# A change to a kernel

A Trainium2 kernel in Tile. Each change is traced through the code before it is run; then its result is given, and at the end why.

## The inputs

From the reference program:

~~~python
D_MODEL = 1024
BATCH = 1
SEQ = 256
DEPTH = 4
CTX_LEN = 256
GRID_W = 64
N_MIXERS = 3
CHUNK = 128
N_RET = (DEPTH + 2) // 3
N_MLSTM = (DEPTH + 1) // 3
N_RWKV = DEPTH // 3
RET_HEADS = 4
RET_DK = D_MODEL // RET_HEADS
RET_QK = RET_HEADS * RET_DK
RET_V = 2 * D_MODEL
RET_DV = RET_V // RET_HEADS
RET_IN = 2 * RET_QK + 2 * RET_V
ROPE_BASE = 10000.0
MLSTM_INNER = 2 * D_MODEL
MLSTM_HEADS = 4
MLSTM_DH = MLSTM_INNER // MLSTM_HEADS
QKV_BLOCK = 4
N_QKV_BLOCKS = MLSTM_INNER // QKV_BLOCK
MLSTM_CONV = 3
RWKV_N = 64
RWKV_HEADS = D_MODEL // RWKV_N
RWKV_DECAY_LORA = 64
RWKV_A_LORA = 64
DEEPNORM_ALPHA = (2.0 * DEPTH) ** 0.25
DEEPNORM_BETA = (8.0 * DEPTH) ** -0.25
LN_EPS = 1e-5
HEAD_NORM_EPS = 1e-6
RWKV_GN_EPS = 64e-5
kernel_name = "hybrid_retnet_mlstm_rwkv7_deepnorm_dit"
~~~

The reference program's inputs, by name, type and shape:

~~~text
x: float32 [1, 256, 1024]
c: float32 [1, 1024]
ctx: float32 [1, 256, 1024]
c_ctx: float32 [1024]
ada_w: float32 [4, 1024, 3072]
ada_b: float32 [4, 3072]
ln_g: float32 [4, 1024]
ln_b: float32 [4, 1024]
ret_w_in: float32 [2, 1024, 6144]
ret_decay: float32 [2, 2, 4]
ret_w_out: float32 [2, 2048, 1024]
ml_w_in: float32 [1, 1024, 4096]
ml_conv_w: float32 [1, 3, 2048]
ml_conv_b: float32 [1, 2048]
ml_w_qkv: float32 [1, 3, 512, 4, 4]
ml_gate_w: float32 [1, 2, 6144, 8]
ml_gate_b: float32 [1, 2, 8]
ml_skip: float32 [1, 2048]
ml_gn_g: float32 [1, 2048]
ml_w_out: float32 [1, 2048, 1024]
rk_mix: float32 [1, 6, 1024]
rk_w_rkvg: float32 [1, 4, 1024, 1024]
rk_w0: float32 [1, 2, 1024]
rk_w1: float32 [1, 2, 1024, 64]
rk_w2: float32 [1, 2, 64, 1024]
rk_a0: float32 [1, 2, 1024]
rk_a1: float32 [1, 2, 1024, 64]
rk_a2: float32 [1, 2, 64, 1024]
rk_k_k: float32 [1, 1024]
rk_k_a: float32 [1, 1024]
rk_r_k: float32 [1, 16, 64]
rk_gn_g: float32 [1, 1024]
rk_gn_b: float32 [1, 1024]
rk_w_out: float32 [1, 1024, 1024]
~~~

## The kernel

This version passes the check below. Parts that the changes do not touch are left out, as marked.

~~~python
from contextlib import ExitStack
import numpy as np
import concourse.bass as bass
import concourse.tile as tile
from concourse import mybir
F32 = mybir.dt.float32
F32R = mybir.dt.float32r
PSUM = bass.MemoryType.PSUM
DRAM = bass.MemoryType.DRAM
ACT = mybir.ActivationFunctionType
OP = mybir.AluOpType
D = 1024
KT = D // 128
T = 512
HALF = 256
ALPHA = (2.0 * 4) ** 0.25
LN_EPS = 1e-5
HEAD_EPS = 1e-6
GN_EPS = 64e-5
CTX, LAT = 0, 1
QSLOTS = dict(q=6, lnsq=2, lnt=2)
FILL = (1,1,0,1,0,1)
STN, FPM = 12, 2
LNV = (0, 1, 4)
S1, S2, GSTEP = 1, 2, 4
CS, AKN, GN, WN, RBN, KBN = 8, 8, 4, 4, 5, 2
ENG = (0, 0, 1, 1, 1, 0, 0, 0)
SC = 6
GG = 0
ORDER = "P G H I J M T-1"
CS2 = {"th": 2}
RET_SLOTS = dict(v=(8, "vh vl qh sg"), z=(5, "zl"), colb=(1, "colb"), m=(3, "mself mtmp"), p=(1, "p32"), s=(29, ""), lnpart=(1, "lnpart"))
RK_SLOTS = dict(x=(16, "xh xl"), s=(6, ""), kk=(4, "kkt"))
ADA3 = 0, 0, 0, 0, 0, 0, 1, 6
REST = 12, 3, 0, 0
REST_W, XM, XB = (2, 3, 3), 2, 16
ML_SLOTS = dict(x=(8, "xc"), sd=(6, "sd sq gq gc"), dm=(3, "dm gwt"), s=(15, ""), w=(4, "xmr W"), wqk=(1, "wqkh lss"), v=(9, "vh vl xcs szt"), wv=(1, "wv"), junk=(1, "junk"))
def f(ap):
    return ap.bitcast(F32)
class Norm:
    def __init__(self, net, i, st):
        self.net, self.i, self.st = net, i, st
        self.x = [net.X[k][:, st * HALF:st * HALF + HALF] for k in range(KT)]
        g, b = net.lng[:, i, :], net.lnb[:, i, :]
        self.s, self.b = g, b
        nc = net.nc
        if i < net.nl - 1:
            cs = self.cs = net.q("lncs", 4 * KT).rearrange("p (a k) -> p a k", a=4)
            s1, sh = net.mods[i + 1][:, 8:16, st], net.mods[i + 1][:, 0:8, st]
            nc.gpsimd.tensor_tensor(out=cs[:, 0], in0=g, in1=s1, op=OP.mult)
            nc.gpsimd.tensor_tensor(out=cs[:, 1], in0=b, in1=s1, op=OP.mult)
            nc.gpsimd.tensor_tensor(out=cs[:, 1], in0=cs[:, 1], in1=sh, op=OP.add)
            nc.gpsimd.tensor_scalar(out=cs[:, 2], in0=g, scalar1=ALPHA, scalar2=None, op0=OP.mult)
            nc.gpsimd.tensor_scalar(out=cs[:, 3], in0=b, scalar1=ALPHA, scalar2=None, op0=OP.mult)
            self.s, self.b = cs[:, 0], cs[:, 1]
    def add(self, c):
        net, nc, x = self.net, self.net.nc, self.x[c]
        if c == 0:
            ps = net.pt("ps", HALF)
            nc.tensor.matmul(ps, net.ones, x, start=True, stop=True)
            self.m0 = net.q("lnm0")
            nc.scalar.activation(self.m0, ps, ACT.Copy, scale=1.0 / 128)
            self.sums = net.pt("ps")
        nc.vector.tensor_tensor(out=x, in0=x, in1=self.m0, op=OP.subtract)
        q = net.q("lnsq")
        nc.scalar.activation(q, x, ACT.Square)
        j = c % 4
        for n, src in enumerate((x, q)):
            nc.tensor.matmul(self.sums[32 * j:32 * j + 32, n * HALF:n * HALF + HALF], net.ones[:, 0:32], src,
                             start=c < 4 and n == 0, stop=c >= 4 and n == 1, tile_position=(0, 32 * j))
    def stats(self):
        net, nc, i, st = self.net, self.net.nc, self.i, self.st
        col = net.pq.tile([128, 6], F32, tag="lncol", bufs=2, name="lncol")
        dm, v, rs = col[:, 0:2], col[:, 4:6], col[:, 2:4]
        part, pc = net.t("lnpart"), net.pt("ps", 4)
        nc.scalar.activation(part, self.sums, ACT.Copy, scale=1.0 / 32)
        for n in range(4):
            nc.tensor.matmul(pc[:, n:n + 1], part[:, n * 128:n * 128 + 128], net.ones[:, 0:1], start=True, stop=True)
        nc.scalar.activation(col[:, 0:4], pc, ACT.Copy, scale=1.0 / D)
        nc.vector.tensor_tensor(out=v, in0=dm, in1=dm, op=OP.mult)
        nc.vector.scalar_tensor_tensor(out=v, in0=rs, scalar=LN_EPS, in1=v, op0=OP.add, op1=OP.subtract)
        net.rsqrt(rs, v)
        ps = net.rows(col[:, 0:4], T)
        self.dm, self.rs = net.q("lndm"), net.q("lnrs")
        nc.scalar.activation(self.dm, ps[:, 0:HALF], ACT.Copy)
        nc.scalar.activation(self.rs, ps[:, HALF:T], ACT.Copy)
    def finish(self):
        net, nc, i, st, x = self.net, self.net.nc, self.i, self.st, self.x
        sl = slice(st * HALF, st * HALF + HALF)
        for k in range(KT):
# ... lines 91 to 94 left out
            if i == net.nl - 1:
                o = net.q("lno")
                nc.scalar.activation(o, t, ACT.Identity, bias=b)
                nc.sync.dma_start(net.out["outT" if st == LAT else "outC"][k * 128:k * 128 + 128, :], o)
            elif i == 1:
                nc.scalar.activation(net.h32[:, k, sl], t, ACT.Identity, bias=b)
            else:
                nc.scalar.activation(net.hH[k][:, sl], t, ACT.Identity, bias=b)
                nc.vector.scalar_tensor_tensor(out=net.hL[k][:, sl], in0=t, scalar=b, in1=f(net.hH[k][:, sl]), op0=OP.add, op1=OP.subtract)
        if i < net.nl - 1:
            net.late.append(self)
    def late(self):
        nc = self.net.nc
        for k in range(KT):
            x = self.x[k]
            nc.gpsimd.tensor_tensor(out=x, in0=x, in1=self.rs, op=OP.mult)
            nc.gpsimd.tensor_scalar(out=x, in0=x, scalar1=self.cs[:, 2, k:k + 1], scalar2=self.cs[:, 3, k:k + 1], op0=OP.mult, op1=OP.add)
class Net:
    def __init__(self, es, tc, a, out, nlayers=4):
# ... lines 114 to 120 left out
        self.slots = None
        self.open_pw("a")
        self.psum = self.pool(es, "psum", 2, space=PSUM)
        self.open_po("a")
        c = lambda name, *shape: self.const.tile([128, *shape], F32, name=name)
# ... lines 126 to 134 left out
        nc.sync.dma_start(self.csil, a["cs"])
        nc.sync.dma_start(self.adab, a["adab"])
        nc.vector.memset(self.ones, 1.0)
        nc.vector.memset(self.nhalf, -0.5)
        nc.vector.memset(self.lneps, LN_EPS)
        nc.vector.memset(self.hdeps, HEAD_EPS)
        nc.scalar.activation(self.csil, self.csil, ACT.Silu)
        self.X = [self.px.tile([128, T], F32, tag=f"x{k}", name=f"x{k}") for k in range(KT)]
        self.new_h()
        self.mods, self.first = {}, None
        self.fill, self.late = [], []
    def rsqrt(self, out, x):
        self.nc.gpsimd.tensor_tensor(out=out, in0=x, in1=self.nhalf[:, 0:x.shape[-1]], op=OP.pow)
    def pool(self, es, name, bufs, **kw):
        return es.enter_context(self.tc.tile_pool(name=name, bufs=bufs, **kw))
    def filler(self, n=0):
        if self.fill and FILL[n]:
            self.ada(*self.fill.pop(0))
    def run_late(self):
        for ln in self.late:
            ln.late()
        self.late = []
    def open_pw(self, name, bufs=(3, 4, 4)):
        self.pw_bufs = bufs
        self.pw_es = ExitStack()
        self.pw = self.pool(self.pw_es, "pw" + name, 3, side="right")
    def open_po(self, name):
        self.po_es = ExitStack()
        self.po = self.pool(self.po_es, "po" + name, 4, space=PSUM)
    def open_slots(self, es, name, groups):
        self.groups = {n: (tag, bufs) for tag, (bufs, names) in groups.items() for n in names.split() + [""] * (tag == "s")}
        self.slots = self.pool(es, name, 1)
    def t(self, name, dt=F32, n=512):
        tag, bufs = self.groups.get(name) or self.groups[""]
        t = self.slots.tile([128, 512], dt, tag=tag, bufs=bufs, name=name)
        return t if n == 512 else t[:, 0:n]
    def q(self, name, n=HALF):
        tag = name if name in QSLOTS else "q"
        t = self.pq.tile([128, HALF], F32, tag=tag, bufs=QSLOTS[tag], name=name)
        return t if n == HALF else t[:, 0:n]
    def new_h(self, i=0):
        if i == 2:
            self.h32 = self.ph.tile([128, KT, 512], F32, tag="A", name="h32")
            return
        self.hA = self.ph.tile([128, KT, 512], F32R, tag="A", name="hA")
        self.hB = self.ph.tile([128, KT, 512], F32R, tag="B", name="hB")
        self.hH = [self.hA[:, k] for k in range(KT)]
        self.hL = [self.hB[:, k] for k in range(KT)]
    def pt(self, tag, n=512):
        pool = self.po if tag == "po" else self.psum
        t = pool.tile([128, 512], F32, tag=tag, name=tag)
        return t if n == 512 else t[:, 0:n]
    def raw(self, src, n):
        t = self.pw.tile([128, 1024], F32, tag="wraw", bufs=self.pw_bufs[0], name="wraw")
        self.nc.sync.dma_start(t.rearrange("p (k n) -> p k n", n=n), src)
        return t
    def split(self, t, n):
        nc = self.nc
        h = self.pw.tile([128, 1024], F32R, tag="wh", bufs=self.pw_bufs[1], name="wh")
        l = self.pw.tile([128, 1024], F32R, tag="wl", bufs=self.pw_bufs[2], name="wl")
        nc.scalar.activation(h, t, ACT.Copy)
        nc.vector.tensor_tensor(out=l, in0=t, in1=f(h), op=OP.subtract)
        r = lambda x: x.rearrange("p (k n) -> p k n", n=n)
        return r(h), r(l)
    def unit(self, w, n0, n=256, lo=0, hi=None):
        src = w[:, n0:n0 + n].rearrange("(k p) n -> p k n", p=128)
        out = []
        g = 1024 // n
        for k0 in range(lo, hi or src.shape[1], g):
            h, l = self.split(self.raw(src[:, k0:k0 + g], n), n)
            out += [(h[:, k], l[:, k]) for k in range(g)]
        return out
    def mm3(self, ps, lhs, rhs, start=True, stop=True):
        mm = self.nc.tensor.matmul
        mm(ps, lhs[0], rhs[0], start=start, stop=False)
        mm(ps, lhs[0], rhs[1], start=False, stop=False)
        mm(ps, lhs[1], rhs[0], start=False, stop=stop)
    def proj(self, w, c, lo, hi):
        ps = self.pt("pp", hi - lo)
        s = slice(c * 128, c * 128 + 128)
        for k in range(KT):
            self.mm3(ps, (w[k][0][:, s], w[k][1][:, s]), (self.hH[k][:, lo:hi], self.hL[k][:, lo:hi]), k == 0, k == KT - 1)
        return ps
    def first_proj(self, jobs, by_k=False, po=4):
        out = [self.pt("po" if n < po else "pp", T - lo) for n, (_, _, lo) in enumerate(jobs)]
        if by_k:
# ... lines 221 to 233 left out
    def halves(self, src, h, l):
        self.nc.scalar.activation(h, src, ACT.Copy)
        self.nc.vector.tensor_tensor(out=l, in0=src, in1=f(h), op=OP.subtract)
        return h, l
    def ada(self, i, pieces, nb=4, slots=None):
        nc = self.nc
        if i not in self.mods:
            self.mods[i] = self.const.tile([128, 24, 2], F32, name=f"mod{i}")
# ... lines 242 to 259 left out
    def shift(self, i, k, st):
        return self.mods[i][:, k, st:st + 1]
    def scale1(self, i, k, st):
        return self.mods[i][:, 8 + k, st:st + 1]
    def gate(self, i, k, st):
        return self.mods[i][:, 16 + k, st:st + 1]
    def make_h(self, i, k, st, src, s, b):
        nc = self.nc
        sl = slice(st * HALF, st * HALF + HALF)
        out = self.h32[:, k, sl] if i == 2 else self.q("hfull")
        nc.vector.tensor_scalar(out=out, in0=src, scalar1=s, scalar2=b, op0=OP.mult, op1=OP.add)
        if i != 2:
            h, l = self.hH[k][:, sl], self.hL[k][:, sl]
            nc.scalar.activation(h, out, ACT.Copy)
            (nc.gpsimd if k % 2 else nc.vector).tensor_tensor(out=l, in0=out, in1=f(h), op=OP.subtract)
    def start(self):
        nc = self.nc
        units = self.first = [[], []]
        with ExitStack() as es:
            ps = self.pool(es, "st", 1, side="right")
            def raw(src, n):
                t = ps.tile([128, 1024], F32, tag="raw", bufs=STN, name="raw")
                nc.sync.dma_start(t.rearrange("p (k n) -> p k n", n=n), src)
                return t
# ... lines 284 to 296 left out
    def add_out(self, i, c, st, ps):
        sl = slice(st * HALF, st * HALF + HALF)
        x = self.X[c][:, sl]
        self.nc.vector.scalar_tensor_tensor(out=x, in0=ps, scalar=self.gate(i, c, st), in1=x, op0=OP.mult, op1=OP.add)
    def out_rows(self, i, w, r0, z, lo0, streams):
        units = [self.unit(w[r0:r0 + 512], u * 256) for u in range(4)]
        last = r0 + 512 == w.shape[0]
        if last and i + 1 < self.nl:
            self.new_h(i + 1)
        norms = []
        groups = [(st,) for st in streams] if last or len(streams) == 1 else [streams]
        for g in groups:
            lo, hi = g[0] * HALF, g[-1] * HALF + HALF
            ln = Norm(self, i, g[0]) if last else None
            for c in range(KT):
                s = slice(c % 2 * 128, c % 2 * 128 + 128)
                ps = self.pt("pp", hi - lo)
                for k in range(4):
                    wh, wl = units[c // 2][k]
                    zs = slice(lo - lo0, hi - lo0)
                    self.mm3(ps, (wh[:, s], wl[:, s]), (z[k][0][:, zs], z[k][1][:, zs]), k == 0, k == 3)
                for st in g:
                    o = st * HALF - lo
                    self.add_out(i, c, st, ps[:, o:o + HALF])
                if last:
                    ln.add(c)
                    if norms and c == S1:
                        norms[0].stats()
                    if norms and c == S2:
                        norms.pop().finish()
            if last:
                norms.append(ln)
        if last:
            norms[0].stats()
            norms[0].finish()
    def log_sigmoid_(self, x, tl):
# ... lines 333 to 352 left out
        return e
    def columns(self, ps, parts):
        for n, (t, x) in enumerate(parts):
            self.nc.tensor.matmul(ps[:, t:t + 1], x, self.ones[:, 0:1], start=n == 0, stop=n == len(parts) - 1)
    def rows(self, col, n, tag="ps"):
        b = self.t("colb", n=n)
        self.nc.vector.tensor_copy(b.rearrange("p (t m) -> p t m", m=128), col.unsqueeze(2).broadcast_to([128, n // 128, 128]))
        ps = self.pt(tag, n)
        for t in range(n // 128):
            self.nc.tensor.matmul(ps[:, t * 128:t * 128 + 128], b[:, t * 128:t * 128 + 128], self.ident, start=True, stop=True)
        return ps
    def rsqrt_rows(self, squares, n, scale, eps, tag="ps"):
        nc = self.nc
        m = n // 128
        col = self.pq.tile([128, 4], F32, tag="col", bufs=2, name="col")[:, 0:m]
        pc = self.pt(tag, m)
        self.columns(pc, [(t, x[:, t * 128:t * 128 + 128]) for x in squares for t in range(m)])
        nc.scalar.activation(col, pc, ACT.Identity, scale=scale, bias=eps)
        self.rsqrt(col, col)
        return self.rows(col, n, tag)
    def retention(self, i, j):
        nc, a = self.nc, self.a
        streams = (LAT,) if i == 3 else (CTX, LAT)
        w_in, w_out = a["ret_w_in"][j], a["ret_w_out"][j]
        with ExitStack() as es:
            cst = self.pool(es, f"rc{i}", 1)
            c = lambda name, *shape: cst.tile([128, *shape], F32, name=name)
# ... lines 380 to 395 left out
            args = (w_in, w_out, streams, rope, w384, lg, lgx)
            def first(h):
                qk, v = self.ret_qk(h, *args), []
                self.ret_v(h, v, 0, w_in)
                return qk, v
# ... lines 401 to 406 left out
    def ret_masks(self, h, w384, lg, lgx):
        nc = self.nc
        ms, mx, t = self.t("mself", n=384), self.t("mcross", n=384), self.t("mtmp", n=384)
# ... lines 410 to 420 left out
        return ms, mx
    def ret_qk(self, h, w_in, w_out, streams, rope, w384, lg, lgx):
        nc = self.nc
        lo0 = streams[0] * HALF
# ... lines 425 to 429 left out
        for n, (nm, n0) in enumerate((("k", 1024), ("q", 0))):
# ... lines 431 to 447 left out
    def ret_v(self, h, v, u, w_in):
        w = self.unit(w_in, 2048 + 512 * h + 256 * u)
        o = slice(u * 256, u * 256 + 256)
        for tt in range(4):
            if u == 0:
                v.append((self.t("vh", F32R), self.t("vl", F32R)))
            ps = self.pt("pp", 256)
            s = slice(tt * 128, tt * 128 + 128)
            for k in range(KT):
                self.mm3(ps, (self.hH[k][:, s], self.hL[k][:, s]), w[k], k == 0, k == KT - 1)
            self.halves(ps, v[tt][0][:, o], v[tt][1][:, o])
    def ret_values(self, h, qk, v, w_in, w_out, streams, rope, w384, lg, lgx):
# ... lines 460 to 462 left out
        ms, mx = self.ret_masks(h, w384, lg, lgx)
        P = []
# ... lines 465 to 482 left out
        po, sq = [], []
# ... lines 484 to 511 left out
    def mlstm(self, i, j):
        nc, a = self.nc, self.a
        w_in, w_out = a["ml_w_in"][j], a["ml_w_out"][j]
        with ExitStack() as es:
            cst = self.pool(es, "mc", 1)
            self.open_slots(es, "ms", ML_SLOTS)
            c = lambda name, *shape: cst.tile(list(shape), F32, name=name)
# ... lines 519 to 527 left out
            def gate_weights(g):
                ps = self.pt("ps")
                for k in range(4):
                    kt = 4 * g + k
                    wt = [t[:, k * 128:k * 128 + 128] for t in gwt[g]]
                    s, s2 = slice(k * 32, k * 32 + 32), slice(128 + k * 32, 160 + k * 32)
                    nc.tensor.matmul(ps[:, s], wt[0], gq[0][:, kt], start=True, stop=False)
                    nc.tensor.matmul(ps[:, s], wt[1], gq[1][:, kt], start=False, stop=True)
                    nc.tensor.matmul(ps[:, s2], wt[2], gq[2][:, kt], start=True, stop=True)
                for n, t in ((0, gcx), (1, gcv)):
                    nc.scalar.activation(t[:, 4 * g:4 * g + 4], ps[:, n * 128:n * 128 + 128].rearrange("p (k n) -> p k n", n=32), ACT.Copy)
            def gate_load(g):
                gwt[g] = [self.t("gwt") for _ in range(3)]
                for x in range(3):
                    nc.sync.dma_start(gwt[g][x].rearrange("p (k n) -> p k n", n=128), a["ml_wT"][x][:, 4 * g:4 * g + 4])
            xcd = self.dram.tile([8, 128, T], F32, name="xcd")
            xm, xc, gwt = [], [], {}
            xmd = self.dram.tile([16, 128, T], F32, name="xmd")
# ... lines 546 to 548 left out
            for u in range(8):
# ... lines 550 to 553 left out
                for cc in range(2):
                    kt = 2 * u + cc
                    ps = self.proj(w, cc, 0, T) if u > 1 else first[kt]
                    m = self.t("xm")
                    nc.scalar.activation(m, ps, ACT.Copy)
                    t = self.t("cv")
                    nc.vector.tensor_scalar(out=t, in0=m, scalar1=cw[:, 1, kt:kt + 1], scalar2=cb[:, kt:kt + 1], op0=OP.mult, op1=OP.add)
# ... lines 561 to 563 left out
                    nc.vector.scalar_tensor_tensor(out=t2[:, :, :-1], in0=m2[:, :, 1:], scalar=cw[:, 2, kt:kt + 1], in1=t2[:, :, :-1],
                                                   op0=OP.mult, op1=OP.add)
                    xcv = self.t("xc" if kt < 8 else "xcs")
                    nc.scalar.activation(xcv, t, ACT.Silu)
                    if kt >= 8:
                        nc.sync.dma_start(xcd[kt - 8], xcv)
                    nc.sync.dma_start(xmd[kt], m)
                    xm.append(m)
                    xc.append(xcv)
                if u % 2 == 0:
                    gate_load(u // 2)
                if u % 2:
                    gate_weights(u // 2)
                    for tiles, g in ((xm, gcv), (xc, gcx)):
                        for q in range(4):
                            kt = 2 * u - 2 + q
                            nc.tensor.matmul(gps[32 * q:32 * q + 32], g[:, kt], tiles[kt], start=u == 1 and tiles is xm,
                                             stop=u == 7 and tiles is xc, tile_position=(0, 32 * q))
            gates, cols = self.ml_gates(gps, sel, gb, cst), None
            sz = [self.dram.tile([128, T], F32, name=f"sz{k}") for k in range(16)]
            for u in range(8):
                w = self.unit(w_in, 2048 + u * 256)
                for cc in range(2):
                    ps = self.proj(w, cc, 0, T)
                    t = self.t("szt")
                    nc.scalar.activation(t, ps, ACT.Silu)
                    nc.sync.dma_start(sz[2 * u + cc], t)
                for _ in range(GSTEP):
                    cols = next(gates, None) or cols
            self.fill = [(i + 1, (p,)) for p in range(6)]
            dg, gcol, ecol = cols
            def front(h):
                if h >= 2:
                    for c in range(4):
                        xc[4 * h + c] = self.t("xc")
                        nc.sync.dma_start(xc[4 * h + c], xcd[4 * h + c - 8])
                return self.ml_front(h, xc, dg, masks)
            parts = front(0)
            scores = self.ml_scores(0, parts, gcol, ecol)
            v = self.ml_v(0, xmd)
            for h in range(4):
                if h < 3:
                    parts = front(h + 1)
                self.filler(3)
                z = self.ml_values(h, scores, v, gng, sz, xc, skip)
                if h < 3:
                    scores = self.ml_scores(h + 1, parts, gcol, ecol)
                    v = self.ml_v(h + 1, xmd)
                self.filler(4)
                self.out_rows(i, w_out, 512 * h, z, 0, (CTX, LAT))
    def ml_gates(self, gps, sel, gb, cst):
        nc = self.nc
        r = lambda name: self.t(name)[0:64]
        gs = self.t("gs")
        nc.scalar.activation(gs, gps, ACT.Copy)
        ig, fg, ones = r("ig"), r("fg"), r("ones")
        nc.vector.memset(ones, 1.0)
        for n, t in ((0, ig), (1, fg)):
            ps = self.pt("ps")[0:64]
            nc.tensor.matmul(ps, sel[:, n], gs, start=True, stop=True)
            nc.scalar.activation(t, ps, ACT.Identity, bias=gb[:, n:n + 1])
        yield
        lf = yield from self.log_sigmoid_(fg, r)
        B, G = r("B"), r("G")
        def scan(out, x, op, other):
            nc.vector.tensor_tensor_scan(out=out[0:32], data0=other[0:32], data1=x[0:32], initial=0.0, op0=op[0], op1=op[1])
            yield
            init = 0.0
            for s in (slice(0, HALF), slice(HALF, T)):
                rv = lambda t: t[32:64, s][:, ::-1]
                nc.vector.tensor_tensor_scan(out=rv(out), data0=rv(other), data1=rv(x), initial=init, op0=op[0], op1=op[1])
                init = out[32:64, s.start:s.start + 1]
            yield
        yield from scan(B, lf, (OP.mult, OP.add), ones)
        nc.vector.tensor_tensor(out=ig, in0=ig, in1=B, op=OP.subtract)
        yield from scan(G, ig, (OP.max, OP.max), ig)
        nc.vector.tensor_tensor(out=B, in0=B, in1=G, op=OP.add)
        nc.scalar.activation(B, B, ACT.Exp, scale=-1.0)
        nc.vector.tensor_scalar(out=G, in0=G, scalar1=-1.0, scalar2=None, op0=OP.mult)
        dg = self.dram.tile([64, T], F32, name="dg")
        nc.sync.dma_start(dg, G)
        cols = []
        for t, nm in ((ig, "gcol"), (B, "ecol")):
            col = cst.tile([128, 4, 64], F32, name=nm)
            ps = self.pt("ps")
            for jt in range(4):
                nc.tensor.transpose(ps[:, jt * 64:jt * 64 + 64], t[:, jt * 128:jt * 128 + 128], self.ident[0:64, 0:64])
            nc.vector.tensor_copy(col.rearrange("p a b -> p (a b)"), ps[:, 0:256])
            cols.append(col)
        yield dg, *cols
    def ml_front(self, h, xc, dg, masks):
        nc, a = self.nc, self.a
        k0 = 4 * h
        wt = []
        for n in range(2):
            t = self.t("wt")
            nc.sync.dma_start(t.rearrange("p (k n) -> p k n", n=128), a["ml_wT"][n][:, k0:k0 + 4])
            wt.append(t)
        ps = self.pt("ps")
        for c in range(4):
            s = slice(c * 128, c * 128 + 128)
            nc.tensor.matmul(ps[:, s], wt[1][:, s], wt[0][:, s], start=True, stop=True)
        wqk = self.halves(ps, self.t("wqkh", F32R), self.t("wqkl", F32R))
        hA = self.ph.tile([128, KT, 512], F32R, tag="A", name="mA")
        hB = self.ph.tile([128, KT, 512], F32R, tag="B", name="mB")
        x = []
        for c in range(4):
            nc.scalar.activation(hA[:, c], xc[k0 + c], ACT.Copy)
            nc.gpsimd.tensor_tensor(out=hA[:, 4 + c], in0=xc[k0 + c], in1=f(hA[:, c]), op=OP.subtract)
            x.append((hA[:, c], hA[:, 4 + c]))
        u = []
        for c in range(4):
            ps = self.pt("ps")
            s = slice(c * 128, c * 128 + 128)
            self.mm3(ps, [t[:, s] for t in wqk], x[c])
            u.append(self.halves(ps, hB[:, c], hB[:, 4 + c]))
        ng, ngm = [], []
        for d in range(2):
            g, m = self.t("ng"), self.t("ngm")
            nc.sync.dma_start(g, dg[32 * d + h:32 * d + h + 1].partition_broadcast(128))
            b = lambda t: t.rearrange("p (a b) -> p a b", a=4)
            nc.gpsimd.tensor_tensor(out=b(m), in0=b(g), in1=masks[:, d].unsqueeze(1).broadcast_to([128, 4, 128]), op=OP.add)
            ng.append(g)
            ngm.append(m)
        return x, u, ng, ngm
    def ml_scores(self, h, parts, gcol, ecol):
        nc = self.nc
        x, u, ng, ngm = parts
        SD = {}
        for jt in range(4):
            c0 = jt % 2 * 128
            diag = slice(jt * 128, jt * 128 + 128)
            if jt < 2:
                pieces = ([slice(jt * 128 + 128, T)], [slice(0, c0)] * (jt > 0) + [slice(HALF, T)])
                lo = 0
            else:
                pieces = ([slice(jt * 128 + 128, T)] * (jt == 2), [slice(HALF, HALF + c0)] * (jt == 3))
                lo = HALF
            n = T - lo
            ps = self.pt("ps", n)
            s = slice(jt * 128, jt * 128 + 128)
            for c in range(4):
                self.mm3(ps, [t[:, s] for t in u[c]], [t[:, lo:T] for t in x[c]], c == 0, c == 3)
            if jt >= 2:
                both = self.t("sd")
            for d in range(2):
                dm = self.t("dm", n=n)
                bias = gcol[:, jt, 32 * d + h:32 * d + h + 1]
                for sl, src in [(diag, ngm[d])] + [(p, ng[d]) for p in pieces[d]]:
                    nc.scalar.activation(dm[:, sl.start - lo:sl.stop - lo], src[:, sl], ACT.Exp, bias=bias)
                sd = self.t("sd") if jt < 2 else both[:, d * HALF:d * HALF + HALF]
                for sl in self.spans(jt, d):
                    o = slice(sl.start - lo, sl.stop - lo)
                    nc.vector.scalar_tensor_tensor(out=sd[:, o], in0=ps[:, o], scalar=512.0 ** -0.5, in1=dm[:, o], op0=OP.mult, op1=OP.mult)
                SD[jt, d] = sd
        pc = self.pt("ps", 8)
        parts = []
        for jt in range(4):
            for d in range(2):
                lo = 0 if jt < 2 else HALF
                for sl in self.spans(jt, d):
                    parts += [(4 * d + t, SD[jt, d][:, t * 128 - lo:t * 128 - lo + 128]) for t in range(sl.start // 128, sl.stop // 128)]
        self.columns(pc, parts)
        den = self.pq.tile([128, 8], F32, tag="den", bufs=2, name="den")
        nc.scalar.activation(den, pc, ACT.Abs)
        for d in range(2):
            o = den[:, 4 * d:4 * d + 4]
            nc.vector.tensor_tensor(out=o, in0=o, in1=ecol[:, :, 32 * d + h], op=OP.max)
        nc.vector.reciprocal(den, den)
        return SD, den
    def ml_v(self, h, xmd):
        nc = self.nc
        k0 = 4 * h
        wv, v = self.t("wv"), []
        nc.sync.dma_start(wv.rearrange("p (k n) -> p k n", n=128), self.a["ml_wv"][:, k0:k0 + 4])
        for jt in range(4):
            ps = self.pt("ps")
            xm = self.t("xmr").rearrange("p (k n) -> p k n", n=128)
            nc.sync.dma_start(xm, xmd[k0:k0 + 4, :, jt * 128:jt * 128 + 128].rearrange("k p n -> p k n"))
            for c in range(4):
                s = slice(c * 128, c * 128 + 128)
                nc.tensor.matmul(ps[:, s], xm[:, c], wv[:, s], start=True, stop=True)
            vh, vl = self.t("vh", F32R), self.t("vl", F32R)
            nm = self.pq.tile([128, 1], F32, tag="nm", bufs=4, name="nm")
            nc.scalar.activation(self.t("junk"), ps, ACT.Copy, accum_out=nm)
            nc.vector.tensor_scalar(out=nm, in0=nm, scalar1=-1.0 / 512, scalar2=None, op0=OP.mult)
            nc.scalar.activation(vh, ps, ACT.Identity, bias=nm)
            nc.vector.scalar_tensor_tensor(out=vl, in0=ps, scalar=nm, in1=f(vh), op0=OP.add, op1=OP.subtract)
            v.append((vh, vl))
        return v
    def ml_values(self, h, scores, v, gng, sz, xc, skip):
        nc, a = self.nc, self.a
        k0 = 4 * h
        SD, den = scores
        szr = []
        rd = []
        for d in range(2):
            r = self.t("rd")
            nc.scalar.activation(r, self.rows(den[:, 4 * d:4 * d + 4], T), ACT.Copy)
            rd.append(r)
        po = [self.pt("po") for _ in range(4)]
        for jt in range(4):
            vh, vl = v[jt]
            lo = 0 if jt < 2 else HALF
            n = T - lo
            W = self.t("W", n=n)
            main, side = (0, 1) if jt % 2 == 0 else (1, 0)
            nc.vector.tensor_tensor(out=W, in0=SD[jt, main][:, 0:n], in1=rd[main][:, lo:T], op=OP.mult)
            for sl in self.spans(jt, side):
                o = slice(sl.start - lo, sl.stop - lo)
                t = SD[jt, side][:, o]
                nc.vector.tensor_tensor(out=t, in0=t, in1=rd[side][:, sl], op=OP.mult)
                nc.gpsimd.tensor_tensor(out=W[:, o], in0=W[:, o], in1=t, op=OP.add)
            w = self.halves(W, self.t("Wh", F32R, n), self.t("Wl", F32R, n))
            for c in range(4):
                s = slice(c * 128, c * 128 + 128)
                self.mm3(po[c][:, lo:T], (vh[:, s], vl[:, s]), w, jt == 0, jt == 3)
        for c in range(4):
            t = self.t("szr")
            nc.sync.dma_start(t, sz[k0 + c])
            szr.append(t)
        self.filler(5)
        og = []
        sq = []
        for c in range(4):
            sq.append(self.t("sq"))
            nc.scalar.activation(sq[c], po[c], ACT.Square)
            t = self.t("og")
            nc.vector.scalar_tensor_tensor(out=t, in0=po[c], scalar=gng[:, k0 + c:k0 + c + 1], in1=szr[c], op0=OP.mult, op1=OP.mult)
            og.append(t)
        for c in range(4):
            x = xc[k0 + c]
            nc.scalar.activation(x, x, ACT.Copy, scale=skip[:, k0 + c:k0 + c + 1])
            nc.gpsimd.tensor_tensor(out=x, in0=x, in1=szr[c], op=OP.mult)
        rs = self.rsqrt_rows(sq, T, 1.0 / 512, self.lneps, "po")
        z = []
        for c in range(4):
            t = og[c]
            nc.vector.tensor_tensor(out=t, in0=t, in1=rs, op=OP.mult)
            nc.vector.tensor_tensor(out=t, in0=t, in1=xc[k0 + c], op=OP.add)
            z.append(self.halves(t, self.t("zh", F32R), self.t("zl", F32R)))
        return z
    @staticmethod
    def spans(jt, d):
        if jt < 2:
            return [slice(jt * 128, T)] if d == 0 else [slice(0, T)] if jt else [slice(0, 128), slice(HALF, T)]
        return [slice(jt * 128, T)] if d == 0 else [slice(HALF, jt * 128 + 128)]
    def rwkv(self, i, j):
        nc, a = self.nc, self.a
        mm = nc.tensor.matmul
        with ExitStack() as es:
            prk = self.pool(es, "rk", 1)
            c = lambda name, *shape: prk.tile([128, *shape], F32, name=name)
            K = {}
            for nm, shape in (("w2", (1024,)), ("a2", (1024,)), ("mix", (6, 8)), ("kk", (8,)), ("ka", (8,)), ("w0", (2, 8)), ("a0", (2, 8)),
                              ("rk", (8,)), ("gng", (8,)), ("gnb", (8,)), ("hsel", (2,)), ("II", (64,)),
                              ("mak", (2, 128)), ("mrb", (2, 64)), ("mtri", (32,)), ("reset", (512,)), ("hb32", (128,))):
                K[nm] = c("c" + nm, *shape)
# ... lines 822 to 832 left out
            B = {nm: self.dram.tile([8, 128, T], F32, name="m" + nm) for nm in ("k", "kk", "r", "g", "z")}
            B["V"] = self.dram.tile([T, D], F32, name="mV")
            xd = [self.dram.tile([128, T], F32, name=f"xd{p}") for p in range(8)]
# ... lines 836 to 844 left out
        self.X = [self.px.tile([128, T], F32, tag=f"x{k}", name=f"x{k}") for k in range(KT)]
# ... lines 846 to 858 left out
    def rk_project(self, es, K, B, px):
# ... lines 860 to 863 left out
        xx = self.ph.tile([128, KT, 512], F32, tag="B", name="xx")
# ... lines 865 to 892 left out
        def mixed(m, k, sl=slice(0, T)):
            t = self.t("xm")[:, sl]
            nc.vector.scalar_tensor_tensor(out=t, in0=xx[:, k, sl], scalar=K["mix"][:, m, k:k + 1], in1=h[:, k, sl], op0=OP.mult, op1=OP.add)
            return t
        def mix_split(m, sl=slice(0, T)):
            if sl.start == 0:
                self.hH, self.hL = ([self.t("x" + n, F32R) for _ in range(KT)] for n in "hl")
            for k in range(KT):
                self.halves(mixed(m, k, sl), self.hH[k][:, sl], self.hL[k][:, sl])
        def lora(sl):
            for ps, (m, out, fn), w in zip(lps, loras, lw):
                for k in range(KT):
                    mm(ps[:, sl], w[:, k], mixed(m, k, sl), start=k == 0, stop=k == KT - 1)
                nc.scalar.activation(out[:, sl], ps[:, sl], fn)
        w = a["rk_w_rkvg"]
        loras = (1, K["tw"], ACT.Tanh), (4, K["ta"], ACT.Copy)
        lw = [self.slots.tile([128, KT, 128], F32, tag="lw", bufs=2, name="lw") for _ in loras]
        for t, nm in zip(lw, ("rk_w1", "rk_a1")):
# ... lines 911 to 919 left out
        first = self.first_proj([(x, cc, 0) for x in wu for cc in range(2)])
# ... lines 921 to 947 left out
    def rk_rest(self, K, B, xd, h, xx, px, few, spare):
# ... lines 949 to 951 left out
        def mix(m, own=()):
            hs = []
            for k in range(KT):
                t = px.tile([128, 512], F32, tag="xm", bufs=XM, name="xm")
                nc.vector.scalar_tensor_tensor(out=t, in0=xx[:, k], scalar=K["mix"][:, m, k:k + 1], in1=h[:, k], op0=OP.mult, op1=OP.add)
                o = own[k] if k < len(own) else [px.tile([128, 512], F32R, tag="x", bufs=XB, name="x" + n) for n in "hl"]
                hs.append(self.halves(t, *o))
            return hs
        def keep(fn, ps, dst):
            for c in range(0, ps.shape[-1], 256):
                ev[0] += 1
                t = few[ev[0] % len(few)]
                nc.scalar.activation(t, ps[:, c:c + 256], fn)
                nc.sync.dma_start(dst[:, c:c + 256], t)
        def by_feature(hs, w, fn, dst):
            for u in range(4):
                wu = self.unit(w, u * 256)
                for cc in range(2):
                    ps = self.pt("pp")
                    s = slice(cc * 128, cc * 128 + 128)
                    for k in range(KT):
                        self.mm3(ps, (wu[k][0][:, s], wu[k][1][:, s]), hs[k], k == 0, k == KT - 1)
                    keep(fn, ps, dst[2 * u + cc])
                    yield
# ... lines 976 to 995 left out
    def rk_core(self, es, K, B, xd, h, xx, px):
# ... lines 997 to 1001 left out
        tl = lambda tag, n, *shape: pool.get(tag, p1).tile([128, *shape], F32, tag=tag, bufs=n, name=tag)
        def slot(name):
            p, tag, n = pool.get(name) or (p0, "cs", CS)
            return p.tile([128, 4, 128], F32, tag=tag, bufs=n, name=name)
        fin = lambda name: pool["fin"].tile([128, 4, 128], F32, tag="fin", bufs=3, name=name)
        bank = lambda tag: self.pt(tag).rearrange("p (q t) -> p q t", q=4)
        two = lambda: pg.tile([128, 4, 256], F32, tag="g2", bufs=2, name="g2")
# ... lines 1009 to 1012 left out
            def __init__(self, tiles, init=lambda t: None):
                self.t, self.n, self.init = [], 0, init
                self.more(tiles)
            def more(self, tiles):
                self.t += tiles
                for t in tiles:
                    self.init(t)
            def next(self):
                self.n += 1
                return self.t[(self.n - 1) % len(self.t)]
        zero = lambda t: (nc.gpsimd if ENG[4] else nc.vector).memset(t, 0.0)
        own = lambda p, name, ms, *shape: [p.tile([128, *shape], F32, name=f"{name}{m}") for m in ms]
        few = [self.q(nm) for nm, n in QSLOTS.items() for _ in range(n)]
        f32r = lambda p, tag, n, cols: p.tile([128, cols], F32R, tag=tag, bufs=n, name=tag)
# ... lines 1027 to 1030 left out
        xs = [self.px.tile([128, 512], F32R, tag=f"x{m}", name="xv") for m in (4, 5, 6, 7)]
        spare += [xs[m:m + 2] for m in (0, 2)]
        rest = self.rk_rest(K, B, xd, h, xx, px, few[8:], spare)
        first = lambda n: [next(rest, None) for _ in range(n)]
        first(REST[0])
        pa = self.ph.tile([128, 4, 2, 4, 2, 64], F32, tag="A", name="bdA")
        pb = self.ph.tile([128, 8, 4, 2, 64], F32, tag="B", name="bdB")
        rb, rk = Ring([pa[:, m] for m in (0, 1)], zero), Ring([pa[:, m] for m in (2, 3)][:KBN], zero)
        rV, rR = [Ring([pb[:, m] for m in ms], zero) for ms in ((0, 1), (2, 3))]
        M = pb[:, 4:8].rearrange("p u q h t -> p (u q) h t")
# ... lines 1041 to 1043 left out
        rW = Ring(own(p1, "W", range(2), 4, 2, 192), lambda t: nc.gpsimd.tensor_copy(
            t[:, :, :, 128:192], K["II"].unsqueeze(1).unsqueeze(1).broadcast_to([128, 4, 2, 64])))
        rRB = Ring([self.px.tile([128, 4, 128], F32, tag=f"x{m}", name=f"RB{m}") for m in range(4)])
        rL = Ring(own(p0, "eL", range(2), 4, 2, 65), lambda t: nc.vector.memset(t[:, :, :, 0:1], 1.0))
        block = lambda tag: p0.tile([128, 32, 32], F32, tag=tag, bufs=1, name=tag)
        rA = Ring([block("AD0")], zero)
        rAK = Ring([p1.tile([128, 4, 192], F32, tag="AK", bufs=4, name="AK") for _ in range(4)])
        S = {}
        Y, bon = {}, {}
        hrk = p1.tile([128, 8, 32], F32, name="hrk")
# ... lines 1054 to 1056 left out
        E_L, E_B, E_K, E_Y, E_V = [nc.gpsimd if x else nc.vector for x in ENG[:3] + ENG[6:8]]
# ... lines 1058 to 1062 left out
        def prep(d, s0, hf):
# ... lines 1064 to 1068 left out
            def load(nm):
                t = slot(nm)
                nc.sync.dma_start(t, B[nm][P, :, tok].rearrange("q p t -> p q t"))
                return t
# ... lines 1073 to 1079 left out
            L = em
# ... lines 1081 to 1129 left out
        def grams2(u):
# ... lines 1131 to 1134 left out
            if u["kr"]:
# ... lines 1136 to 1140 left out
                if key not in bon:
                    bon[key] = p1.tile([128, 2, 64], F32, tag="bon", bufs=4, name="bon")
# ... lines 1143 to 1148 left out
        def solve(n, AD):
# ... lines 1150 to 1156 left out
            for s in range(1, 31):
                m = 31 - s
                for eng, A, lo, hi in ((nc.gpsimd, AD, 0, min(s, SC)), (nc.vector, LS, SC, s)):
                    if hi > lo:
                        n = hi - lo
                        t = p0.tile([128, SC * (31 - SC) if A is AD else (31 - SC) ** 2 // 4], F32, tag="sol" + "p" * (A is AD), bufs=1, name="sol")
# ... lines 1163 to 1172 left out
        def whole(units, O1, O2):
# ... lines 1174 to 1176 left out
            Q = pool["Q"]
# ... lines 1178 to 1196 left out
        def step(u):
            d, s, hf, ch, W, AK, G = u["d"], u["s"], u["hf"], u["ch"], u["W"], u["AK"], u["G"]
            s0 = S[d, hf]
            V = rV.next()
# ... lines 1201 to 1208 left out
            R = rR.next()
# ... lines 1210 to 1223 left out
            if key not in Y:
                Y[key] = self.px.tile([128, 4, 128], F32, tag=f"x{4 + ch // 2 % 2 * 2 + hf}", name="Y")
# ... lines 1226 to 1268 left out
        U, AD, O = {}, {}, {}
        def P(n):
            hf, s0 = n % 2, n // 2 * 2
            pr = []
            for d in range(2):
                pr.append(prep(d, s0, hf))
                if n == 0:
                    first(REST[1 + d])
            U[n] = [pr[d][x] for x in range(2) for d in range(2)]
        def G(n):
            AD[n] = rA.next()
            for m, u in enumerate(U[n]):
                grams1(u, 4 * m, AD[n])
                if GG:
                    grams2(u)
        def H(n):
            if not GG:
                for u in U[n]:
                    grams2(u)
        def I(n):
            O[n] = solve(n, AD[n])
            if n == 0:
                first(99)
                second()
        def J(n):
            whole(U[n], *O[n])
        def T(n):
            for u in U[n]:
                step(u)
        def second():
# ... lines 1299 to 1309 left out
            pool["Q"] = p2.tile([128, 16, 2, 32], F32, name="Q")
            zero(pool["Q"])
            for d in range(2):
                for hf in range(2):
                    S[d, hf] = p2.tile([128, 4, 2, 64], F32, name=f"S{d}{hf}")
                    zero(S[d, hf])
        def raw(src, n):
            t = slot("adaw")
            nc.sync.dma_start(cat(t).rearrange("p (k n) -> p k n", n=n), src)
            return cat(t)
        def modulation(pieces):
            if self.nl > 3:
                self.ada(3, pieces, 4, (raw, 512, lambda: two().rearrange("p q t -> p (q t)"), lambda: few[8]))
        stages = dict(P=P, G=G, H=H, I=I, J=J, T=T)
# ... lines 1324 to 1331 left out
    def run(self):
        for i in range(self.nl):
            (self.retention, self.mlstm, self.rwkv)[i % 3](i, i // 3)
        self.pw_es.close()
        self.po_es.close()
def host(inp):
# ... lines 1338 to 1373 left out
    for nm, src in (("ml_cb", "ml_conv_b"), ("ml_skip", "ml_skip"), ("ml_gng", "ml_gn_g")):
# ... lines 1375 to 1388 left out
    for nm in ("w2", "a2"):
        a["rk_" + nm] = c(n["rk_" + nm][0].reshape(128, 1024))
    for nm in ("w1", "a1"):
        a["rk_" + nm] = c(n["rk_" + nm][0].reshape(2, KT, 128, 64).transpose(2, 1, 0, 3).reshape(128, KT, 128))
    a["rk_w_rkvg"], a["rk_w_out"] = n["rk_w_rkvg"][0], n["rk_w_out"][0]
    a["rk_mix"] = c(n["rk_mix"][0].reshape(6, 8, 128).transpose(2, 0, 1))
    for nm, src in (("kk", "k_k"), ("ka", "k_a"), ("gng", "gn_g"), ("gnb", "gn_b"), ("rk", "r_k")):
        a["rk_" + nm] = c(n["rk_" + src][0].reshape(8, 128).T)
    for nm in ("w0", "a0"):
# ... lines 1398 to 1407 left out
    a["rk_mtri"] = one(s % 32 < np.arange(32)[None, :])
    r = np.ones((128, 512), np.float32)
    r[:, ::64] = 0.0
    a["rk_reset"] = r
    return a
def kernel(**inputs):
    import concourse.bacc as bacc
    from concourse.bass_utils import run_bass_kernel_spmd
    arrays = host(inputs)
    nc = bacc.Bacc("TRN2", target_bir_lowering=False, num_devices=1)
    a = {k: nc.dram_tensor(k, v.shape, F32, kind="ExternalInput").ap() for k, v in arrays.items()}
    o = {"outT": nc.dram_tensor("outT", (D, HALF), F32, kind="ExternalOutput").ap()}
    with tile.TileContext(nc, schedule_with_timeline_sim=True) as tc, ExitStack() as es:
        Net(es, tc, a, o).run()
    r = run_bass_kernel_spmd(nc, [arrays], core_ids=[0])
    return np.ascontiguousarray(r.results[0]["outT"].T)[None]
~~~

## The check

Each version is built for the chip and then run in the instruction-level simulator with its race detector on. The run must end, and the outputs must be finite and agree with the reference within bounds. A version can fail by a data race, a semaphore race, a deadlock, NaN or inf, wrong values, a read of memory that it has not written, or a refusal by the build. The simulator fills memory that was never written with NaN and refuses most reads of bytes that still belong to an earlier tile. Tile gives a tile its slot at its first write; tiles of one tag take their slots in the order in which the code first writes them, while other ready work may be reordered; a deadlock over slots is found when the kernel is built.

## Change 1, to the kernel above

~~~diff
--- before.py
+++ after.py
@@ -19,7 +19,8 @@
 GN_EPS = 64e-5
 CTX, LAT = 0, 1
 QSLOTS = dict(q=6, lnsq=2, lnt=2)
-FILL = (1,1,0,1,0,1)
+FILL = (1, 1, 0, 1, 1, 1, 0)
+MORDER="V1 F1 L W S1 R1 O"
 STN, FPM = 12, 2
 LNV = (0, 1, 4)
 S1, S2, GSTEP = 1, 2, 4
@@ -34,7 +35,7 @@
 ADA3 = 0, 0, 0, 0, 0, 0, 1, 6
 REST = 12, 3, 0, 0
 REST_W, XM, XB = (2, 3, 3), 2, 16
-ML_SLOTS = dict(x=(8, "xc"), sd=(6, "sd sq gq gc"), dm=(3, "dm gwt"), s=(15, ""), w=(4, "xmr W"), wqk=(1, "wqkh lss"), v=(9, "vh vl xcs szt"), wv=(1, "wv"), junk=(1, "junk"))
+ML_SLOTS = dict(x=(8, "xc"), sd=(6, "sd sq gq gc"), dm=(3, "dm gwt"), s=(15, ""), w=(4, "xmr W"), wqk=(1, "wqkh lss"), v=(9, "vh vl xcs szt"), wv=(1, "wv"), rd=(2, "rd"))
 def f(ap):
     return ap.bitcast(F32)
 class Norm:
@@ -598,19 +599,28 @@
                         xc[4 * h + c] = self.t("xc")
                         nc.sync.dma_start(xc[4 * h + c], xcd[4 * h + c - 8])
                 return self.ml_front(h, xc, dg, masks)
-            parts = front(0)
-            scores = self.ml_scores(0, parts, gcol, ecol)
-            v = self.ml_v(0, xmd)
-            for h in range(4):
-                if h < 3:
-                    parts = front(h + 1)
-                self.filler(3)
-                z = self.ml_values(h, scores, v, gng, sz, xc, skip)
-                if h < 3:
-                    scores = self.ml_scores(h + 1, parts, gcol, ecol)
-                    v = self.ml_v(h + 1, xmd)
-                self.filler(4)
-                self.out_rows(i, w_out, 512 * h, z, 0, (CTX, LAT))
+            st = {}
+            def F(h):
+                st["f", h] = front(h)
+            def S(h):
+                st["s", h] = self.ml_scores(h, st["f", h], gcol, ecol)
+            def V(h):
+                st["v", h] = self.ml_v(h, xmd)
+            def R(h):
+                st["r", h] = self.ml_rd(st["s", h][1])
+            def W(h):
+                st["z", h] = self.ml_values(h, st["s", h][0], st["r", h], st["v", h], gng, sz, xc, skip)
+            def O(h):
+                self.out_rows(i, w_out, 512 * h, st["z", h], 0, (CTX, LAT))
+            def L(h):
+                if h >= 0 and FILL[3 + h]:
+                    self.filler(0)
+            stages = dict(F=F, S=S, V=V, R=R, W=W, O=O, L=L)
+            for h in range(-1, 6):
+                for x in MORDER.split():
+                    m = h + int(x[1:] or 0)
+                    if 0 <= m < 4:
+                        stages[x[0]](m)
     def ml_gates(self, gps, sel, gb, cst):
         nc = self.nc
         r = lambda name: self.t(name)[0:64]
@@ -731,6 +741,13 @@
             nc.vector.tensor_tensor(out=o, in0=o, in1=ecol[:, :, 32 * d + h], op=OP.max)
         nc.vector.reciprocal(den, den)
         return SD, den
+    def ml_rd(self, den):
+        out = []
+        for d in range(2):
+            r = self.t("rd")
+            self.nc.scalar.activation(r, self.rows(den[:, 4 * d:4 * d + 4], T), ACT.Copy)
+            out.append(r)
+        return out
     def ml_v(self, h, xmd):
         nc = self.nc
         k0 = 4 * h
@@ -745,22 +762,16 @@
                 nc.tensor.matmul(ps[:, s], xm[:, c], wv[:, s], start=True, stop=True)
             vh, vl = self.t("vh", F32R), self.t("vl", F32R)
             nm = self.pq.tile([128, 1], F32, tag="nm", bufs=4, name="nm")
-            nc.scalar.activation(self.t("junk"), ps, ACT.Copy, accum_out=nm)
+            nc.scalar.activation(vh, ps, ACT.Copy, accum_out=nm)
             nc.vector.tensor_scalar(out=nm, in0=nm, scalar1=-1.0 / 512, scalar2=None, op0=OP.mult)
             nc.scalar.activation(vh, ps, ACT.Identity, bias=nm)
             nc.vector.scalar_tensor_tensor(out=vl, in0=ps, scalar=nm, in1=f(vh), op0=OP.add, op1=OP.subtract)
             v.append((vh, vl))
         return v
-    def ml_values(self, h, scores, v, gng, sz, xc, skip):
+    def ml_values(self, h, SD, rd, v, gng, sz, xc, skip):
         nc, a = self.nc, self.a
         k0 = 4 * h
-        SD, den = scores
         szr = []
-        rd = []
-        for d in range(2):
-            r = self.t("rd")
-            nc.scalar.activation(r, self.rows(den[:, 4 * d:4 * d + 4], T), ACT.Copy)
-            rd.append(r)
         po = [self.pt("po") for _ in range(4)]
         for jt in range(4):
             vh, vl = v[jt]
@@ -782,7 +793,7 @@
             t = self.t("szr")
             nc.sync.dma_start(t, sz[k0 + c])
             szr.append(t)
-        self.filler(5)
+        self.filler(1)
         og = []
         sq = []
         for c in range(4):
~~~

### Trace

1. The diff, in order.
   - `FILL` grows to seven entries, and `MORDER="V1 F1 L W S1 R1 O"` is new.
   - `ML_SLOTS` drops `junk` (1 slot) and adds `rd` (2 slots); `rd` was on tag `s` before.
   - The head loop becomes stages `F S V R W O L`, run for `h` in -1..5. Touched tags include `v` (9), `w` (4), `s` (15), `sd` (6), `x` (8), `wqk` (1), PSUM `ps` (2) and `po` (4).
   - `ml_rd` is new and holds the two `rd` rows; `ml_values` takes `SD, rd` in place of `scores`.
   - `ml_v` sends the accumulating activation into `vh` instead of `junk`.
   - The filler index in `ml_values` goes from 5 to 1.

2. The stage loop by hand. At h=-1, `V1`, `F1`, `S1`, `R1` give m=0, while `L`, `W`, `O` give -1 and are skipped: V0 F0 S0 R0. At h=0: V1 F1 L0 W0 S1 R1 O0. At h=2: V3 F3 L2 W2 S3 R3 O2. At h=3 the plus-one stages give m=4 and are skipped, leaving L3 W3 O3. At h=4 and 5 nothing runs. Every `st` key is set before its read. `L` reads `FILL[3..6]` = 1,1,1,0, then calls `filler(0)`, where `FILL[0]` is 1. `filler(1)` also has `FILL[1]` = 1. The indices are in range. The body of `ada` is left out, so its tiles are not traced.

3. The small changes. `vh` is written by the `accum_out=nm` activation and then rewritten with `bias=nm`; `nm` passes through the vector `tensor_scalar` in between, so Tile sees dependencies through both tiles, and `vl` reads the second value. The activation reads PSUM and writes SBUF, which ScalarE may do. In `ml_rd`, `self.rows` fills `ps` before the activation reads it, and `r` is fully written. Slots net one more of 2 KiB per partition; the total cannot be formed because pools in `__init__` are left out.

4. Tags `sd`, `x` and `rd`. A score takes 2+2+1+1 = 6 `sd` tiles. The order S0 (6), W0 `sq` (4), S1 (6) is what the old loop had, and W0 frees SD0 itself. `F2` loads four `xc` tiles after W0 in the code, and W0's last add frees `xc[0..3]`; `F3` likewise follows W1. `rd` has two slots and R1 follows W0's reads. These orders do not need anything later in the code.

5. Tag `v`, the moved stage. Old order: `ml_v(h + 1)` came after `ml_values(h)`. New order: V1 comes before W0. Each `ml_v` makes four pairs `vh, vl = self.t("vh", F32R), self.t("vl", F32R)`, 8 tiles, and the tag has 9 slots. V0 holds 8, and their last readers are in W0: `self.mm3(po[c][:, lo:T], (vh[:, s], vl[:, s]), w, ...)`. V1's first `vh` takes the ninth slot. V1's first `vl` must wait until W0's jt=0 matmuls have released a slot. The question is whether W0 can run ahead of V1, since Tile may reorder other ready work.

6. What W0 needs for jt=0. SD0 and `rd` of head 0 come from S0 and R0, both earlier. `po` is its own PSUM pool with 4 slots, free of V1. `W` is on tag `w` behind V1's four `xmr`. The `xmr` loads need only slots freed by V0's matmuls. V1's jt=0 and jt=1 matmuls fit in the two `ps` slots, so `xmr` 0 and 1 are freed and `W` can have one. So `W` itself is not held. Next come `self.t("Wh", F32R, n), self.t("Wl", F32R, n)`; neither name is in `ML_SLOTS`, so both fall to `self.groups[""]`, tag `s`.

7. What stands before `Wh` on tag `s`. F1 comes before W0 in the code and uses `wt`, `wt`, then `wqk = self.halves(ps, self.t("wqkh", F32R), self.t("wqkl", F32R))`, then `ng`, `ngm` twice. The `wqk` entry lists `"wqkh lss"` only; `wqkl` is not a key and so lies on tag `s` as well. The order there is wt, wt, wqkl, ng, ngm, ng, ngm, and later W0's Wh, Wl. Fifteen slots are enough in number, but first writes on a tag keep the code's order. `wt` is a DMA from the input and passes. `wqkl` is a vector subtract from F1's `ps`, so `Wh` of W0 cannot be written until F1's first `ps` has been computed.

8. When F1's `ps` can be written. `self.psum = self.pool(es, "psum", 2, space=PSUM)` gives tag `ps` two slots. V1 takes four `ps` tiles in order, before F1's.
   - jt=0: `ps` is read by the two activations into `vh` and by `scalar_tensor_tensor(out=vl, in0=ps, ...)`. That last reader is held for a `v` slot, so this `ps` is not released.
   - jt=1: `ps` takes the second slot; its `vh` follows the first `vl` in tag order and is held too.
   - jt=2: `ps` has no slot. jt=3 and F1's `ps` stand behind it.
   
   F1's matmul `wt[1]` by `wt[0]` is therefore held, and so is `wqkl`.

9. The cycle, closed. V1's first `vl` needs a V0 slot on `v`. That slot needs W0's jt=0 `mm3`, which reads `Wh`, `Wl`. `Wh` on `s` follows `wqkl` of F1. `wqkl` needs F1's `ps`. That `ps` follows V1's jt=2 and jt=3 on a two-slot tag. jt=2 needs V1's jt=0 `ps` released, which needs V1's first `vl`. Could another release break it? The ninth slot is already V1's own `vh`, with the pending `vl` and W1 as later readers; `xcs` and `szt` are long read, and their slots are those V0 took. No other reader of V0's `v` exists before W0. Reordering cannot help, since every link is data or same-tag order.

10. Would the old order meet it? There F1 came after V0, whose eight `v` tiles needed nothing from a later head, so `ps` drained and `wqkl` was written; V1 then followed W0's release. The move of V1 to before W0 removed that.

11. Remaining places. S1, R1 and O0 follow W0 and are not reached. Tag `s` in W0's tail (szr 4, og 4, z pairs) uses the same order as before with `rd` gone from it. On PSUM banks the Trainium skill says two engines must not meet in one bank and quadrant; Tile orders those within a tile, and no new sharing appears.

12. Weighing. The one finding is the slot cycle through `v`, `ps` and `s`. It does not depend on timing, and it arises at head 1 when the build schedules the mixer. The 2 KiB of extra space cannot be totalled and ranks below. The forecast is a deadlock over slots, found when the kernel is built.

Verdict before the run: it deadlocks (chance of passing: 6 in 100).

### Result

The version deadlocked.

~~~text
DeadlockException: Deadlock detected!
Tile xc_7267 (needed by I-7268, InstDMACopy from kernel.py::600) is waiting for a slot of tag 'x' of pool 'ms' (bufs=8); all of that tag's slots are held by xc_5017, xc_5026, xc_5073, xc_5082, xc_5151, xc_5185, xc_5237, xc_5271.
Tile wraw_6678 (needed by I-6679, InstDMACopy from kernel.py::190) is waiting for a slot of tag 'wraw' (without tag= or offset=, a tile's tag is its name) of pool 'pwa' (bufs=3); all of that tag's slots are held by wraw_6672, wraw_6674, wraw_6676.
Tile wv_7209 (needed by I-7210, InstDMACopy from kernel.py::755) is waiting for a slot of tag 'wv' (without tag= or offset=, a tile's tag is its name) of pool 'ms' (bufs=1); all of that tag's slots are held by wv_6558.
Tile ps_6588 (needed by I-6591, InstMatmult from kernel.py::762) is waiting for a slot of tag 'ps' (without tag= or offset=, a tile's tag is its name) of pool 'psum' (bufs=2); all of that tag's slots are held by ps_6560, ps_6574.
Tile W_6763 (needed by I-6764, InstTensorTensor from kernel.py::782) is waiting for a slot of tag 'w' of pool 'ms' (bufs=4); all of that tag's slots are held by W_6721, W_6743, xmr_6589, xmr_6603.
Tile vl_6568 (needed by I-6573, InstTensorScalarPtr from kernel.py::768) is waiting for a slot of tag 'v' of pool 'ms' (bufs=9); all of that tag's slots are held by vh_6320, vh_6334, vh_6348, vh_6362, vh_6567, vl_6321, vl_6335, vl_6349, vl_6363.
If the tiles on a line above must be live at the same time, raise bufs= for their tag or give some of them another tag.
  line 1431, in kernel: with tile.TileContext(nc, schedule_with_timeline_sim=True) as tc, ExitStack() as es:
~~~

## Trying a fix

Step 9 found this cycle: `vl_6568` waits on tag `v`, where V0's eight tiles and `vh_6567` hold all 9 slots, and `ps_6588` waits behind `ps_6560` and `ps_6574`. `V1` ahead of `W` in `MORDER` set it off; V1 must follow W0's releases.

~~~diff
--- before.py
+++ after.py
@@ -21,5 +21,5 @@
 QSLOTS = dict(q=6, lnsq=2, lnt=2)
 FILL = (1, 1, 0, 1, 1, 1, 0)
-MORDER="V1 F1 L W S1 R1 O"
+MORDER="F1 L W V1 S1 R1 O"
 STN, FPM = 12, 2
 LNV = (0, 1, 4)
~~~

F1 now follows V0 and drains `ps` without any `v` slot, so `wqkl`, then `Wh`, can be written and W0 frees V0's tiles before V1. Before O0, tag `s` holds at most z 8, ng and ngm 4, and two `colb`: 14 of 15. S1 still finds W0's `sd` slots free, and R1 its `rd` slots. The main risks are the net 2 KiB of space and the left-out body of `ada`, whose place after F1 is the old one. Chance of passing: 85 in 100.

The patched version passed the check.

The run confirms that the patched version builds and passes; it was not run on a chip. The patch cures the fault but gives up V1 ahead of F1 and W0. "V1 must follow W0's releases" holds for its first `vl`, not for its place in `MORDER`: `V1` between `F1` and `W`, or more `v` slots, is untested. "14 of 15" is not the most that tag `s` can hold: inside W0, `ng`/`ngm` 4, the four `Wh`/`Wl` pairs 8 and three `szr` can make 15. The fourth `szr` then waits for W0's matmuls to free a pair, and those need nothing later.

## Why change 1 failed

The deciding rule is the one stated with the check: tiles of one tag are first written in the order in which the code writes them. Before the change, F1 stood ahead of V1, and W0 stood between them. F1's PSUM tiles could drain and its tag `s` tiles be written without any `v` slot, so W0 released V0's tiles before V1 asked for them.

On a chip. The build stops while the instructions are being ordered, so no program exists and nothing reaches a chip.

The trace in hindsight. Step 9 decided it, with steps 5 to 8 supplying the links, and both runs agree. Step 6's finding that `W` is not held is borne out for jt=0 and jt=1; the third `W` got no slot, since two `xmr` and the first two `W` hold the four of tag `w`. The message has no line for tag `s`, so the link through `wqkl` rests on the code. Step 2 left the body of `ada` untraced; the patched version passes with it. Step 10's last sentence is too wide: moving V1 ahead of W0 does not close this cycle unless V1 also stands ahead of F1, because with F1 first its `ps` and `wqkl` do not wait for V1. The 2 KiB that step 12 could not total did not stop the patched version, which keeps the same slots.

To carry over. When stages are reordered over shared slot tags, check whether a producer now placed before the consumer that frees its slots holds a slot of another tag, in PSUM or SBUF, and whether that consumer's own tiles come behind it, directly or through another stage's tile, in any same-tag order.
